# A change to a kernel

A Trainium2 kernel in raw Bass. Each change is traced through the code before it is run; then its result is given, and at the end why.

## The inputs

From the reference program:

~~~python
D_MODEL = 2048
BATCH = 1
SEQ = 512
DEPTH = 1
D_MIX = D_MODEL
NSA_HEADS = 8
NSA_KV_HEADS = 2
NSA_GROUP = NSA_HEADS // NSA_KV_HEADS
NSA_HEAD_DIM = 128
NSA_WIDTH = NSA_HEADS * NSA_HEAD_DIM
NSA_KV_WIDTH = NSA_KV_HEADS * NSA_HEAD_DIM
CMP_BLOCK = 32
CMP_STRIDE = 16
SLC_BLOCK = 64
SLC_TOP_N = 16
WINDOW = 512
SLC_QBLK = 64
WIN_QBLK = 128
RWKV_WIDTH = D_MIX - NSA_WIDTH
RWKV_HEAD_DIM = 64
RWKV_HEADS = RWKV_WIDTH // RWKV_HEAD_DIM
DECAY_LORA = 64
AAA_LORA = 64
SHIFT_COLS = 3 * RWKV_WIDTH + DECAY_LORA + AAA_LORA
NUM_BUCKETS = 32
MAX_DISTANCE = 1024
NORM_EPS = 1e-6
RWKV_GN_EPS = 64e-5
COL_Q = NSA_WIDTH
COL_KV = 6 * NSA_KV_WIDTH
COL_GATE = 3 * NSA_HEADS
COL_ZA = NSA_WIDTH
COL_ZB = RWKV_WIDTH
IN_COLS = COL_Q + COL_KV + COL_GATE + COL_ZA + SHIFT_COLS + COL_ZB
DEPTH_2 = 2
CHUNK = 64
Q_BLOCK = 128
N_MIXERS = 2
EPS = 1e-6
A_HEADS = 16
A_NOPE = 128
A_ROPE = 64
A_QK = A_NOPE + A_ROPE
A_V = 128
A_Q_LORA = 512
A_KV_LORA = 512
A_WIDTH = A_HEADS * A_V
def setup_inputs(seed=0):
    out = dict(first_inputs(seed))
    for name, value in second_inputs(seed + 1).items():
        if name != "x":
            out[name + "_2"] = value
    return out
def setup_inputs(seed=0):
    import zlib
    import numpy as np
    out = dict(_drawn_inputs(seed))
    spreads = {}
    factors = {'cmp_pos_k': 8.0,
     'rwkv_ln_b': 3.672,
     'a_norm_2': 8.0,
     'a_q_norm_2': 8.0,
     'a_kv_norm_2': 8.0,
     'a_q_gain_2': 8.0,
     'a_k_gain_2': 8.0,
     'b_norm_2': 4.89,
     'b_q_gain_2': 8.0,
     'b_k_gain_2': 8.0,
     'b_lambda_q2_2': 36.07,
     'b_lambda_k2_2': 9.693,
     'b_subln_2': 178.058,
     'b_lambda_q1_2': 2.824,
     'b_lambda_k1_2': 5.071}
    for name, (base, spread) in spreads.items():
        noise = np.random.default_rng([zlib.crc32(name.encode()), seed]).standard_normal(out[name].shape)
        drawn = base * np.exp(spread * noise) if base else spread * noise
        out[name] = __import__('jax').numpy.asarray(drawn.astype(out[name].dtype))
    for name, factor in factors.items():
        out[name] = (out[name] * factor).astype(out[name].dtype)
    return out
~~~

## The kernel

This version passes the check below. Parts that the changes do not touch are left out, as marked.

~~~python
from contextlib import ExitStack, contextmanager
import numpy as np
import concourse.bass as bass
from concourse import mybir
F32 = mybir.dt.float32
F32R = mybir.dt.float32r
I32 = mybir.dt.int32
ALU = mybir.AluOpType
ACT = mybir.ActivationFunctionType
AX = mybir.AxisListType.X
P = 128
T = 512
TB = T // P
# ... lines 14 to 17 left out
EPS = 1e-6
# ... lines 19 to 32 left out
NGATE = 24
AH, AV = 16, 128
# ... lines 35 to 49 left out
    at, out = 0, {}
# ... lines 51 to 59 left out
        at, w = cols[name]
# ... lines 61 to 102 left out
    for base, rows in ((0, ROWS0), (P, ROWS1)):
        at = base
# ... lines 105 to 129 left out
        at = [aligned(nc)]
# ... lines 131 to 147 left out
        at = aligned(nc)
# ... lines 149 to 151 left out
        at = aligned(nc)
# ... lines 153 to 202 left out
        at, n = self.cc[name]
# ... lines 204 to 207 left out
        at, out = 0, []
# ... lines 209 to 224 left out
        at = 0
# ... lines 226 to 243 left out
def start(k, st, res_out):
# ... lines 245 to 248 left out
    rows = ra.rearrange("p (b n) -> p b n", n=P)
# ... lines 250 to 269 left out
    with k.block() as block:
        @block.sync
        def _(sp):
# ... lines 273 to 276 left out
            def part(n):
                r, b, cc, src = parts[n]
                m, w = src.shape
                sp.dma_start(rows[r:r + m, b, cc:cc + w], src).then_inc(r_in, 16)
# ... lines 281 to 303 left out
        def _(pool):
            nc.gpsimd.memset(EPSC, EPS).then_inc(eps_set, 1)
# ... lines 306 to 407 left out
    def add(self, w, c0, k0, nk, width=P):
# ... lines 409 to 427 left out
        at = 0
# ... lines 429 to 443 left out
    def matmuls(self, pe, n, bank, xh, xl, k0, start, stop, part=None, parts=2):
# ... lines 445 to 482 left out
    def tokens(self, pe, n, bank, blocks, xh, xl, k0, start=True, stop=True):
# ... lines 484 to 522 left out
        self.at = [0, 0, at]
# ... lines 524 to 539 left out
def nsa(k, st, tiles, ntile, res_out):
# ... lines 541 to 549 left out
    FB = VTF[:, 0:T + P]
    KK = room.tiles(4).rearrange("p (r g) t -> p r g t", r=2)
    KV = [room.tiles(3), room.tiles(3)]
    HL, Q = KV[0][:, 0:2, :], KV[1][:, 0:2, :]
# ... lines 554 to 558 left out
        at = l // STRIDE
        return KV[n].rearrange("p g (s i) -> p g s i", i=T // STRIDE)[:, :, l % STRIDE, at:at + NCMP]
    Z, EV, S = room.tiles(2), room.tiles(2), room.tiles(3)
# ... lines 562 to 606 left out
    with k.block() as block:
# ... lines 608 to 684 left out
        def _(pe):
# ... lines 686 to 722 left out
            def turned_values(n):
# ... lines 724 to 729 left out
                rows = NGATE if n == 4 else P
# ... lines 731 to 854 left out
        def _(dve):
            V = nc.vector
            TTn, STT, TS = V.tensor_tensor, V.scalar_tensor_tensor, V.tensor_scalar
# ... lines 858 to 910 left out
            def hidden(n):
# ... lines 912 to 919 left out
                STT(out=HB, in0=B[4][:, 0:NG], scalar=CST, in1=SIGM, op0=ALU.add, op1=ALU.mult).then_inc(hb, 1)
# ... lines 921 to 934 left out
            def bias(n):
# ... lines 936 to 945 left out
                STT(out=S[:, j, 0:w], in0=B[n % 2][:, 0:w], scalar=SCALE, in1=bb, op0=ALU.mult, op1=ALU.add).then_inc(s_b, 1)
# ... lines 947 to 949 left out
                TS(MX[:, 4 + j:5 + j], MX[:, j:j + 1], MAX_FLOOR, None, ALU.min).then_inc(s_max, 1)
            def scale(n):
                h, (br, tb), w, j = n // NI, br_tb(n), wid(n), n % 3
                dve.wait_ge(s_exp, n + 1)
                TS(MX[:, 12 + j:13 + j], MX[:, 8 + j:9 + j], 1e-30, None, ALU.max).then_inc(s_sum, 1)
# ... lines 955 to 960 left out
                TS(S[:, j, 0:w], S[:, j, 0:w], MX[:, 20 + j:21 + j], None, ALU.mult).then_inc(s_p, 1)
# ... lines 962 to 1010 left out
    def wait(self, eng, i, *steps):
        for s in steps if i >= 0 else ():
            e, name = s.split(".")
            eng.wait_ge(self.sem[e], i * self.n[e] + self.order[e][name])
    def did(self, instruction, e, name):
        assert self.order[e][name] == self.next[e] % self.n[e] + 1, (e, name, self.next[e] % self.n[e])
        self.next[e] += 1
        instruction.then_inc(self.sem[e], 1)
def rwkv(k, st, tiles, first, OU):
# ... lines 1020 to 1028 left out
    AR = k.STG
# ... lines 1030 to 1039 left out
    SQ = take(T)
# ... lines 1041 to 1046 left out
    RQ = take(4 * 2 * TB).rearrange("p (n b e) -> p n b e", n=4, e=2)
# ... lines 1048 to 1058 left out
    N = Marks(k, "rwkvp",
              pe=["zw", "za", "ss", "rk", "tV", "tB", "tK", "tA", "bs"],
              act=["sgw", "sqk", "sga", "root", "rb", "ew", "ewi", "ewp", "am", "tokV", "tokB", "tokK", "tokA"],
              dve=["z0", "dr", "mr", "dk", "mk", "dv", "mv", "nmax", "nrec", "scan", "lp", "kn", "ba", "bt", "kp", "kt", "at", "rt", "bo", "wc", "bon"])
    G = Marks(k, "rwkvg", pe=["g0", "g1", "lm", "g2", "g3"], act=["gf0", "gf1"], dve=["gb0", "gb1", "t0a0", "t0a1", "gb2", "gb3", "tt0a", "t0b"])
    S = Marks(k, "rwkvs",
              pool=[f"lot{l}" for l in levels],
              pe=[f"{x}{h}{l}" for l in levels[:-1] for x in "xt" for h in halves] + ["uv"] + [f"{x}{h}{NL - 1}" for x in "xt" for h in halves] + ["pt0", "pt1", "gt", "h", "y", "q"] + [f"s{c}" for c in range(1, NCH - 1)] + ["yf"],
              act=[f"xc{h}{l}" for l in levels for h in halves] + ["uvc", "ptc0", "ptc1"],
              dve=[f"{x}{h}{l}" for l in levels[:-1] for h in halves for x in ("ta", "tb")] + [f"tb{h}{NL - 1}" for h in halves] + ["gti0", "gti1", "hb0", "hb1"] + [f"su{c}" for c in range(1, 4)] + ["qt0", "qt1"] + [f"su{c}" for c in range(4, NCH - 1)])
# ... lines 1069 to 1102 left out
    def rows(e):
        return slice(64 * e, 64 * e + 64)
# ... lines 1105 to 1114 left out
    with k.block() as block:
        @block.sync
        def _(sp):
            def load(i):
# ... lines 1119 to 1124 left out
                for e, w in ((0, "rwkv_w2"), (1, "rwkv_a2")):
                    sp.dma_start(W2[rows(e), :], d[w][0, :, i * P:(i + 1) * P]).then_inc(ld, 16)
# ... lines 1127 to 1196 left out
        def _(pe):
# ... lines 1198 to 1314 left out
            def sums(i, l):
                for h in halves:
                    S.wait(pe, i, f"act.xc{h}{l}")
                    if l > 1:
                        S.wait(pe, i, f"dve.tb{h}{l - 1}")
                    for c in range(HC):
                        for p in halves:
                            last = mm(B[2 + h][rows(p), tok(c)], X[rows(p), HC * h + c, :], TT[rows(p), h, 1, c, :], start=True, stop=True)
                        for p in halves if l < NL - 1 else ():
                            last = mm(B[h][rows(1 - p), tok(HC + c)], TT[rows(p), h, 1, c, :], X[rows(p), HC * h + c, :], start=True, stop=True)
                    S.did(last, "pe", f"t{h}{l}")
            def value_scores(i):
# ... lines 1327 to 1331 left out
                S.did(each(range(NCH), lambda c, e: mm(B[7][rows(e), tok(c)], GB[rows(e), c, 2, :], TOK[rows(e), V_, c, :], start=True, stop=True)), "pe", "uv")
            def solved(i):
                S.wait(pe, i, "act.uvc")
                N.wait(pe, i, "act.tokA")
                for h in halves:
                    S.wait(pe, i, f"dve.tb{h}{NL - 1}")
                    S.did(each(range(HC), lambda c, e: mm(B[h][rows(e), blk(c)], TT[rows(e), h, 1, c, :], TOK[rows(e), 0:2, HC * h + c, :], start=True, stop=True)), "pe", f"pt{h}")
            def increments(i):
                S.wait(pe, i, "act.ptc0", "act.ptc1", f"dve.tb1{NL - 1}")
                S.did(crossed(range(TB), lambda c2, e, p: mm(B[2 + p][rows(e), tok(c2)], P1TA[rows(p), 2 * c2 + e, 1, :], TOK[rows(p), B_, 2 * c2 + e, :], start=True, stop=True)), "pe", "gt")
                for c2 in range(TB):
                    crossed((c2,), lambda c2, e, p: mm(B[p][rows(e), tok(c2)], TOK[rows(p), K_, 2 * c2 + e, :], TOK[rows(p), V_, 2 * c2 + e, :], start=True, stop=False))
                    last = crossed((c2,), lambda c2, e, p: mm(B[p][rows(e), tok(c2)], TOK[rows(p), B_, 2 * c2 + e, :], P1TA[rows(p), 2 * c2 + e, 0, :], start=False, stop=True))
                S.did(last, "pe", "h")
            def outputs(i):
# ... lines 1347 to 1351 left out
                for c2 in range(TB):
                    crossed((c2,), lambda c2, e, p: mm(out_bank(i, p)[rows(e), tok(2 * c2 + p)], P1TA[rows(p), 2 * c2 + e, 0, :], GB[rows(p), 2 * c2 + e, 1, :], start=(c2 == 0), stop=False))
                    last = crossed((c2,), lambda c2, e, p: mm(out_bank(i, p)[rows(e), tok(2 * c2 + p)], TOK[rows(p), V_, 2 * c2 + e, :], GB[rows(p), 2 * c2 + e, 3, :], start=False, stop=False))
                S.did(last, "pe", "y")
            def queries_solved(i):
                S.wait(pe, i, "dve.gti0", "dve.gti1")
                S.did(crossed(range(TB), lambda c2, e, p: mm(B[2 + p][rows(e), tok(TB + c2)], P1TA[rows(p), 2 * c2 + e, 1, :], GB[rows(p), 2 * c2 + e, 1, :], start=True, stop=True)), "pe", "q")
            def state(i, c):
# ... lines 1360 to 1364 left out
                for e in heads:
                    last = mm(B[1][rows(e), 0:CH], GTI[rows(e), c, :], prev[rows(e), :], start=True, stop=True)
                S.did(last, "pe", f"s{c}")
            def from_state(i):
                S.wait(pe, i, "dve.qt0", "dve.qt1", f"dve.su{NCH - 2}")
                for c in range(1, NCH):
                    for e in heads:
                        state = HB[rows(e), 0, :] if c == 1 else ST[rows(e), c, :]
                        last = mm(out_bank(i, c % 2)[rows(e), tok(c)], state, QT[rows(e), tok(c)], start=False, stop=(c >= NCH - 2))
# ... lines 1374 to 1382 left out
            def variances(i):
                E.wait(pe, i, "act.sqy")
                for b in range(TB):
                    last = mm(B[5][:, 2 * b:2 * b + 2], SQ[:, blk(b)], C("cmask"), start=True, stop=True)
# ... lines 1387 to 1421 left out
            for i in range(NPAIR):
                more, tail = i + 1 < NPAIR, i > 0
                fill(i, "start")
                for l in levels:
                    products(i, l)
                    fill(i, f"x{l}")
                    sums(i, l)
# ... lines 1429 to 1481 left out
        def _(act):
# ... lines 1483 to 1537 left out
            def out_squares(i):
# ... lines 1539 to 1542 left out
                E.did(A(SQ, B[7][:, :], ACT.Square), "act", "sqy")
# ... lines 1544 to 1550 left out
            def high(i):
                E.wait(act, i, "dve.yz")
                if i < NPAIR - KEPT:
                    E.wait(act, i, "pe.vt")
                    x = r32(SQ)
# ... lines 1556 to 1643 left out
        def _(dve):
            V = nc.vector
            TTn, STT, TS = V.tensor_tensor, V.scalar_tensor_tensor, V.tensor_scalar
# ... lines 1647 to 1650 left out
            STT(out=TW, in0=M[:, 0, :], scalar=k.prm("mu", 24), in1=WA[:, 1:T + 1], op0=ALU.mult, op1=ALU.add).then_inc(w_m, 1)
            TS(OMK, k.PRM[:, PC["k_a"]:PC["k_a"] + NPAIR], -1.0, 1.0, ALU.mult, ALU.add).then_inc(w_m, 1)
# ... lines 1653 to 1657 left out
            def mixed(i, n):
# ... lines 1659 to 1669 left out
                N.did(STT(out=M[:, n, :], in0=DT, scalar=k.prm("mu", i + mu), in1=IN[:, n, 1:T + 1], op0=ALU.mult, op1=ALU.add), "dve", "m" + x)
            def key_means(i):
                N.wait(dve, i, "pe.ss")
                N.did(TS(RQ[:, 0, :, :], B[6 if i else 5][:, 0:2 * TB].rearrange("p (b e) -> p b e", e=2), 1e-24, None, ALU.max), "dve", "nmax")
# ... lines 1674 to 1681 left out
            def unit_keys(i):
                N.wait(dve, i, "pe.rk")
                N.did(STT(out=KK, in0=M[:, 1, :], scalar=k.prm("k_k", i), in1=B[7][:, :], op0=ALU.mult, op1=ALU.mult), "dve", "kn")
# ... lines 1685 to 1696 left out
            def removals(i):
# ... lines 1698 to 1700 left out
                N.did(STT(out=AR[:, 0, :], in0=KK, scalar=-1.0, in1=EWP, op0=ALU.mult, op1=ALU.mult), "dve", "at")
# ... lines 1702 to 1705 left out
            def bonus(i):
                N.wait(dve, i, "dve.at")
                N.did(STT(out=EWP, in0=M[:, 0, :], scalar=k.prm("r_k", i), in1=M[:, 1, :], op0=ALU.mult, op1=ALU.mult), "dve", "bo")
# ... lines 1709 to 1758 left out
            def state(i, c):
# ... lines 1760 to 1762 left out
                S.did(STT(out=ST[:, c + 1, :], in0=B[1][:, 0:CH], scalar=WC2[i % 2][:, c:c + 1], in1=HB[:, c, :], op0=ALU.mult, op1=ALU.add), "dve", f"su{c}")
            def out_means(i):
                E.wait(dve, i, "pe.var")
                E.did(TS(RQ[:, 2, :, :], B[5][:, 0:2 * TB].rearrange("p (b e) -> p b e", e=2), 1.0 / 64, GN_EPS, ALU.mult, ALU.add), "dve", "ve")
# ... lines 1767 to 1769 left out
            def out_normed(i):
                E.wait(dve, i, "pe.vt")
                E.did(STT(out=Y, in0=Y, scalar=k.prm("ln_w", i), in1=root_bank(i)[:, :], op0=ALU.mult, op1=ALU.mult), "dve", "yn")
            def out_bonus(i):
                E.wait(dve, i, "dve.yn")
                E.did(STT(out=Y, in0=Y, scalar=k.prm("ln_b", i), in1=BON2[i % 2], op0=ALU.add, op1=ALU.add), "dve", "yb")
# ... lines 1776 to 1779 left out
            def low(i):
                E.wait(dve, i, "act.xh")
                hi, lo = (SQ, r32(Z)) if i < NPAIR - KEPT else (f32(k.XH[:, i + NPAIR, :]), k.XL[:, i + NPAIR, :])
# ... lines 1783 to 1975 left out
def mixed_out(k, st, OU, angles, YL):
    nc = k.nc
    Y = k.AR[:, 8 * T:24 * T].rearrange("p (c t) -> p c t", t=T)
    SQ, ACC = k.STG, k.AR[:, 30 * T:31 * T]
# ... lines 1980 to 1989 left out
    with k.block() as block:
# ... lines 1991 to 1998 left out
        def _(pe):
# ... lines 2000 to 2008 left out
            for j, x in enumerate((ACC, SQ[:, 1, :])):
# ... lines 2010 to 2017 left out
            for b in range(TB):
                nc.tensor.transpose(RSB[:, b * P:(b + 1) * P], SQ[:, 0, b * P:(b + 1) * P], k.c("ident"))
            pe.wait_ge(m_evac, KT)
        @block.scalar
        def _(act):
            nc.scalar.activation(k.XH[:, KT - 1, :], YL, ACT.Copy).then_inc(m_hi, 1)
            st.split_high(act, W0 + 5)
            for n in range(KT):
# ... lines 2026 to 2033 left out
                nc.scalar.activation(SQ[:, n % 2, :], Y[:, n, :] if n < KT - 1 else OUTB[n % 4][:, :], ACT.Square).then_inc(m_sq, 1)
# ... lines 2035 to 2043 left out
        def _(pool):
            for n in range(KT - 1):
                pool.wait_ge(m_sq, n + 1)
                if n == 0:
                    nc.gpsimd.tensor_copy(ACC, SQ[:, 0, :]).then_inc(m_acc, 1)
                else:
                    pool.wait_ge(m_acc, n)
                    nc.gpsimd.tensor_tensor(ACC, ACC, SQ[:, n % 2, :], ALU.add).then_inc(m_acc, 1)
        @block.vector
        def _(dve):
            nc.vector.memset(EPSC, EPS).then_inc(m_eps, 1)
# ... lines 2055 to 2081 left out
            nc.vector.tensor_copy(SQ[:, 0, :].rearrange("p (b t) -> p b t", t=P), RT4.unsqueeze(2).broadcast_to([P, TB, P])).then_inc(m_diag, 1)
            st.split_low(dve, OU[KT - 1, 1] + 4)
def latent_units(st, w, wq, wkv, w_out):
# ... lines 2085 to 2091 left out
    NP = AH // 2
# ... lines 2093 to 2106 left out
    for i in range(1, NP):
# ... lines 2108 to 2112 left out
    VU[NP - 1] = kv_unit(NP - 1, P)
# ... lines 2114 to 2116 left out
def latent(k, st, units, res_out):
# ... lines 2118 to 2120 left out
    NP = AH // 2
    QK = AV + 64
# ... lines 2123 to 2137 left out
    SQ, SWS = tiles(3), take(T)
# ... lines 2139 to 2145 left out
    RM, RS, RQ, KS = take(24, 1), take(16, 1), [take(8, 1), take(8, 1)], take(8, 1)
# ... lines 2147 to 2153 left out
    XO = {1: (k.XHT[8:], k.XLT[8:]), 0: (CH_, CL)}
    RT = [COS, SIN] + [DM[:, b, :] for b in range(TB)]
    SQO, ACC = k.STG, KPR
    NHI = [k.XHT[c] for c in range(8)] + [k.XLT[c] for c in range(8)]
    NLO = [k.ARR[:, c, :] for c in range(KT)]
    SB, TBK, OB, FB, MB = B[0:2], B[2:4], B[4], B[5:7], B[7]
    OBK = (MB, FB[0], FB[1])
    TURNED, COLS = (MB, SB[0]), KPR[:, 0:TB * KT]
    AU, KU, QRU, QNU, VU, OU = units
# ... lines 2163 to 2172 stand in the diff
    R = Marks(k, "mlat", dve=[f"{x}{u}{e}" for u in steps for e in heads for x in "rp"], pe=[f"t{u}{e}" for u in steps for e in heads], act=[f"c{u}{e}" for u in steps for e in heads])
    for i in range(NP):
        st.by[KU[i]] = lambda eng, i=i: N.wait(eng, i, "pe.k1")
        st.by[QRU[i]] = lambda eng, i=i: N.wait(eng, i, "pe.qr")
        st.by[QNU[i]] = lambda eng, i=i: N.wait(eng, i, "pe.qn1")
        st.by[VU[i]] = lambda eng, i=i: V_.wait(eng, i, "pe.b")
    O = Marks(k, "mlao", pe=["v0", "v1"], dve=["o0", "o1", "lo"], act=["hi"])
    kp_q, kp_s, kp_m, kp_c, gk = (k.sem("kpe_" + x) for x in ("square", "step", "mul", "sums", "gains"))
# ... lines 2181 to 2194 left out
    def rows(e):
        return slice(64 * e, 64 * e + 64)
# ... lines 2197 to 2202 left out
    def spilled(i):
        return 4 <= i < NP - 2
    NSPILL = NP - 6
    with k.block() as block:
        @block.sync
        def _(sp):
# ... lines 2209 to 2225 left out
            def back():
                V_.wait(sp, NP - 1, "pe.b")
# ... lines 2228 to 2230 left out
            def residual(n):
# ... lines 2232 to 2234 left out
                elif n == 2:
                    S.wait(sp, NP - 1, "dve.b31")
# ... lines 2237 to 2255 left out
            gate_store(2 * NP - 1)
            gates(0)
            for i in range(NP):
# ... lines 2259 to 2262 left out
                if i + 1 < NP:
                    gates(i + 1)
                st.load(sp, UT + 4 * i + 6)
                if i == NP - 1:
# ... lines 2267 to 2270 left out
            for n in range(KT):
                for m in halves:
                    if UT + 4 * NP + 4 + 2 * n + m < OU[KT - 1, 0] + 5:
                        st.load(sp, UT + 4 * NP + 4 + 2 * n + m)
# ... lines 2275 to 2280 left out
        def _(pe):
            mm = nc.tensor.matmul
            ident = C("ident")
            def key(i, e):
                if i:
                    N.wait(pe, i - 1, f"dve.cq{1 - e}", f"act.sq{1 - e}")
# ... lines 2287 to 2290 left out
            def sums(src, at, n=1):
                for tb in steps:
                    last = mm(MB[:, at + tb * n:at + (tb + 1) * n], src[:, blk(tb)], C("cmask") if n == 2 else C("ones", 0, 1), start=True, stop=True)
                return last
            def keys_turned(i, e):
# ... lines 2296 to 2298 left out
                else:
                    N.wait(pe, i - 1, "dve.meanq")
                    if i == 0:
                        pe.wait_ge(kp_c, 1)
                for tb in steps:
                    last = nc.tensor.transpose(MB[:, blk(tb)], KF[:, e, blk(tb)], ident)
                N.did(last, "pe", f"kt{e}")
            def key_factors(i, e):
# ... lines 2307 to 2309 left out
                for tb in steps:
                    last = nc.tensor.transpose(FB[e][:, blk(tb)], SQ[:, e, blk(tb)], ident)
                N.did(last, "pe", f"rk{e}")
            def rotary(i):
                N.wait(pe, i, "dve.kr0")
                N.did(st.features(pe, QRU[i], FB[0][:, :], 0, CH_, CL, 0), "pe", "qr")
            def query(i, e):
                if e:
                    N.wait(pe, i, "dve.qg", "act.sqr")
# ... lines 2319 to 2329 stand in the diff
            def value(i, j):
                if i + 1 < NP:
                    N.wait(pe, i + 1, f"dve.ck{j}")
                else:
                    N.wait(pe, i, f"dve.cq{1 - j}", f"act.sq{1 - j}")
                V_.did(st.tokens(pe, VU[i], FB[j], (2 * j, 2 * j + 1), CH_, CL, 4), "pe", "ab"[j])
            def scores(i, u):
                if u == 0:
                    if i == 0:
                        pe.wait_ge(a_norm, 8)
                    N.wait(pe, i, "dve.cq1", "pool.krl")
                    W.wait(pe, i, "pool.qrl")
# ... lines 2342 to 2348 left out
                for q, x in ((QRH, KRH), (QRH, KRL), (QRL, KRH)):
                    for e in heads:
                        last = mm(SB[e][:, :], q[rows(e), blk(u)], x[rows(e), :], start=False, stop=(q is QRL))
# ... lines 2352 to 2375 left out
            def out_unit(n, h, part=None):
                if h == 1 and n < 3:
                    if n == 0:
                        N.wait(pe, NP - 1, "dve.meanq")
                        O.wait(pe, 3, "dve.lo")
                    else:
                        V_.wait(pe, NP - 1, f"act.{'ab'[n - 1]}")
# ... lines 2383 to 2386 left out
                elif n == 0 and part == 1:
                    O.wait(pe, NP - 1, "dve.lo")
# ... lines 2389 to 2424 left out
                for b in steps:
                    last = nc.tensor.transpose(SB[x][:, blk(b)], RN[:, blk(b)], ident)
                last.then_inc(a_spread, 1)
            def rotary_key():
                pe.wait_ge(kp_q, 1)
                for tb in steps:
                    last = mm(MB[:, tb:tb + 1], SQ[:, 2, blk(tb)], C("cmask", 0, 1), start=True, stop=True)
                last.then_inc(kp_m, 1)
# ... lines 2433 to 2439 stand in the diff
                tile(t)
                for f in after.get(t, ()):
                    f()
            for i in range(NP):
                q = i + 1
                more = q < NP
                if more:
                    key(q, 0)
# ... lines 2448 to 2467 left out
                    out_unit(1, 1)
                values(i, 0)
                if more:
                    rotary(q)
                turned(i, 2)
                if more:
                    query(q, 0)
                else:
# ... lines 2476 to 2482 stand in the diff
                    query_sums(q, 1)
                    scores(q, 0)
            out_unit(0, 0, 0)
            values(NP - 1, 1)
            for n in (1, 2):
                out_unit(n, 0, 0)
            for n in range(3):
                out_unit(n, 0, 1)
# ... lines 2491 to 2493 left out
            S.wait(pe, NP - 1, "dve.b31")
            pe.wait_ge(o_lo, 8)
            st.matmuls(pe, OU[KT - 1, 0] + 1, SB[0], NHI, NLO, 0, True, False)
        @block.scalar
        def _(act):
            A = nc.scalar.activation
            def key_square(i, e):
                N.wait(act, i, f"pe.kt{e}")
                N.wait(act, i - 1, "pe.qns", "dve.meank")
                for tb in steps:
                    last = A(SQ[:, e, blk(tb)], MB[:, blk(tb)], ACT.Square, accum_out=KS[:, e * TB + tb:e * TB + tb + 1])
# ... lines 2505 to 2511 stand in the diff
                N.did(A(SQ[:, e, :], FB[1 - e][:, :], ACT.Square), "act", f"sq{e}")
            def key_high(i, e):
                N.wait(act, i, f"dve.kg{e}")
                S.wait(act, i - 1, "pe.s3")
                N.did(A(KNH[e], KF[:, e, :], ACT.Copy), "act", f"kh{e}")
            def swapped(x, e):
                r = 64 * e
                A(SWS[r:r + 32, :], x[r + 32:r + 64, :], ACT.Copy, scale=-1.0)
                return A(SWS[r + 32:r + 64, :], x[r:r + 32, :], ACT.Copy)
            def rotary_swap(i):
                N.wait(act, i, "dve.qg")
                W.wait(act, i - 1, "dve.qa")
                swapped(QRF, 0)
                W.did(swapped(QRF, 1), "act", "sw")
# ... lines 2526 to 2529 left out
            def rotary_key_high(i):
                N.wait(act, i, "dve.kr1")
                S.wait(act, i - 1, "pe.s3")
                N.did(A(KRH, KRF, ACT.Copy), "act", "krh")
            def rotary_high(i):
                W.wait(act, i, "dve.qa")
                S.wait(act, i - 1, "pe.s3")
                W.did(A(QRH, QRF, ACT.Copy), "act", "qrh")
            def root(i, x):
                at = 0 if x == "k" else 2 * TB
                N.wait(act, i, "dve.mean" + x)
                N.did(A(RS[:, at:at + 2 * TB], RM[:, at:at + 2 * TB], ACT.Sqrt), "act", "root" + x)
# ... lines 2542 to 2559 left out
            def high(i):
# ... lines 2561 to 2565 left out
                else:
                    if i >= 4:
                        V_.wait(act, NP - 1, "pe.b")
                    x = k.XH[:, slot(i):slot(i) + 2, :] if i < 4 else k.RESR[:, slot(i):slot(i) + 2, :]
                O.did(A(x, Z[i % 2], ACT.Copy), "act", "hi")
            def square(c):
# ... lines 2572 to 2574 left out
                A(SQ[:, c % 3, :], RAW[:, c, :], ACT.Square).then_inc(a_sq, 1)
# ... lines 2576 to 2588 left out
            def rotary_key_square():
                act.wait_ge(a_evac, KPE_TILE + 1)
                act.wait_ge(a_sum, 8)
                A(SQ[:, 2, :], KPR, ACT.Square).then_inc(kp_q, 1)
# ... lines 2593 to 2631 left out
            for i in range(NP):
                q = i + 1
                more = q < NP
                exps(i, 0)
                st.split_high(act, UT + 4 * i + 3)
                if 1 <= i < NP - 1:
# ... lines 2638 to 2672 left out
            high(NP - 1)
            last = UT + 4 * NP + 3
            for n in range(KT):
                for u in range(last, OU[n, 0] + 4):
                    st.split_high(act, u)
                last = max(last, OU[n, 0] + 4)
                act.wait_ge(o_evac, n + 1)
                if n >= 2:
                    act.wait_ge(o_acc, n - 1)
                A(SQO[:, n % 2, :], RT[n % 6], ACT.Square).then_inc(o_sq, 1)
                A(NHI[n], RT[n % 6], ACT.Copy, scale=k.prm("b_norm", n)).then_inc(o_hi, 1)
# ... lines 2684 to 2689 stand in the diff
                    pool.wait_ge(a_spread, x)
                Pt(RN, SQ[:, 4 * x % 3, :], SQ[:, (4 * x + 1) % 3, :], ALU.add).then_inc(a_sum, 2)
                for c in (4 * x + 2, 4 * x + 3):
                    pool.wait_ge(a_sum, c)
                    pool.wait_ge(a_sq, c + 1)
                    Pt(RN, RN, SQ[:, c % 3, :], ALU.add).then_inc(a_sum, 1)
            for i in range(NP):
                for e in heads:
                    N.wait(pool, i, f"act.kh{e}")
                    S.wait(pool, i - 1, "pe.s3")
# ... lines 2700 to 2707 stand in the diff
                    nc.gpsimd.tensor_copy(ACC, SQO[:, 0, :]).then_inc(o_acc, 1)
                else:
                    pool.wait_ge(o_acc, n)
                    nc.gpsimd.tensor_tensor(ACC, ACC, SQO[:, n % 2, :], ALU.add).then_inc(o_acc, 1)
        @block.vector
        def _(dve):
            V = nc.vector
            TTn, STT, TS = V.tensor_tensor, V.scalar_tensor_tensor, V.tensor_scalar
            def do(name, ins):
                N.did(ins, "dve", name)
            def key_copy(i, e):
                N.wait(dve, i, f"pe.k{e}")
                N.wait(dve, i - 1, f"pool.kl{e}")
                do(f"ck{e}", V.tensor_copy(KF[:, e, :], FB[e][:, :]))
            def query_copy(i, e):
                N.wait(dve, i, f"pe.qn{e}")
                S.wait(dve, i - 1, "pe.s3")
                do(f"cqh{e}", V.tensor_copy(QNH[e], FB[1 - e][:, :]))
                N.wait(dve, i, f"dve.cqh{e}")
                do(f"cq{e}", TTn(QNL[e], FB[1 - e][:, :], f32(QNH[e]), ALU.subtract))
            def key_means(i):
                N.wait(dve, i, "act.sk1")
                kpc = KPC.unsqueeze(1).broadcast_to([P, 2, TB])
                do("meank", STT(out=RM[:, 0:2 * TB].rearrange("p (e b) -> p e b", e=2), in0=KS.rearrange("p (e b) -> p e b", e=2), scalar=1.0 / QK, in1=kpc, op0=ALU.mult, op1=ALU.add))
            def key_diagonals(i):
                N.wait(dve, i, "act.rootk")
                do("reck", V.reciprocal(RS[:, 0:2 * TB], RS[:, 0:2 * TB]))
                N.wait(dve, i, "dve.reck")
                for e in heads:
                    r = RS[:, e * TB:(e + 1) * TB].unsqueeze(2).broadcast_to([P, TB, P])
                    do(f"dg{e}", V.tensor_copy(SQ[:, e, :].rearrange("p (b t) -> p b t", t=P), r))
            def keys(i):
                N.wait(dve, i - 1, "pool.krl")
                for e in heads:
                    N.wait(dve, i, f"pe.rk{e}")
                    x = KF[:, e, :]
                    do(f"kg{e}", STT(out=x, in0=x, scalar=GK, in1=FB[e][:, :], op0=ALU.mult, op1=ALU.mult))
                    do(f"kr{e}", TTn(KRF[rows(e), :], KPR[rows(e), :], FB[e][rows(e), :], ALU.mult))
            def rotary_gain(i):
                N.wait(dve, i, "pe.qr")
                W.wait(dve, i - 1, "pool.qrl")
                do("qg", TS(QRF, FB[0][:, :], k.prm("q_gain", 1), None, ALU.mult))
            def rotary_turn(i):
                x = QRF
                W.wait(dve, i, "act.sw")
                W.did(TTn(SWS, SWS, SIN, ALU.mult), "dve", "sws")
                W.did(TTn(x, x, COS, ALU.mult), "dve", "qc")
                W.wait(dve, i, "dve.qc")
# ... lines 2756 to 2764 stand in the diff
                do("rq", TS(RQ[i % 2], RS[:, 2 * TB:4 * TB], QK ** -0.5, None, ALU.mult))
            def bias(i, u):
                S.wait(dve, i, f"pe.s{u}")
                N.wait(dve, i, "dve.rq")
                for e in heads:
                    j = 2 * (u % 2) + e
                    x = S_[:, u % 2, e, :]
                    if u < 2:
# ... lines 2773 to 2776 left out
                    S.did(STT(out=x, in0=SB[e][:, :], scalar=RQ[i % 2][:, c:c + 1], in1=DM[:, u, :], op0=ALU.mult, op1=ALU.add), "dve", f"b{u}{e}")
                    S.wait(dve, i, f"dve.b{u}{e}")
                    S.did(V.tensor_reduce(MX[:, j:j + 1], x, AX, ALU.max, negate=True), "dve", f"m{u}{e}")
            def scale(i, u):
                for e in heads:
# ... lines 2782 to 2786 left out
                    R.did(TS(x, x, MX[:, 8 + j:9 + j], None, ALU.mult), "dve", f"p{u}{e}")
# ... lines 2788 to 2806 left out
            def out_low(n):
                dve.wait_ge(o_hi, n + 1)
                STT(out=NLO[n], in0=RT[n % 6], scalar=k.prm("b_norm", n), in1=f32(NHI[n]), op0=ALU.mult, op1=ALU.subtract).then_inc(o_lo, 1)
# ... lines 2810 to 2820 left out
            def residual(n):
                STT(out=Y[:, n, :], in0=Y[:, n, :], scalar=k.prm("post_g", n), in1=OB[:, :], op0=ALU.mult, op1=ALU.mult).then_inc(h_y, 1)
# ... lines 2823 to 2825 left out
            def residual_low(n):
                dve.wait_ge(h_hi, n + 1)
                STT(out=k.XLT[n], in0=k.RES[:, n, :], scalar=k.prm("a_norm", n), in1=f32(k.XHT[n]), op0=ALU.mult, op1=ALU.subtract).then_inc(h_lo, 1)
            def row_mean():
                dve.wait_ge(h_sq, KT)
                V.tensor_reduce(RM[:, 0:TB], COLS.rearrange("p (b c) -> p b c", c=KT), AX, ALU.add).then_inc(h_stat, 1)
                dve.wait_ge(h_stat, 1)
                TS(RS[:, 0:TB], RM[:, 0:TB], 1.0 / D, EPS, ALU.mult, ALU.add).then_inc(h_mean, 1)
# ... lines 2834 to 2842 left out
            def latent_factor(x):
                dve.wait_ge(a_col, x + 1)
                TS(RS[:, 0:TB], SB[x][:, 0:TB], 1.0 / A_LORA, EPS, ALU.mult, ALU.add).then_inc(a_mean, 1)
# ... lines 2846 to 2849 left out
            def normed(x):
                dve.wait_ge(a_spread, x + 1)
                for c in range(4 * x, 4 * x + 4):
                    STT(out=RAW[:, c, :], in0=RAW[:, c, :], scalar=k.prm(("q_norm", "kv_norm")[x], c % 4), in1=SB[x][:, :], op0=ALU.mult, op1=ALU.mult).then_inc(a_norm, 1)
# ... lines 2854 to 2857 left out
            def rotary_key_gain():
                dve.wait_ge(kp_q, 1)
                TS(KPR, KPR, k.prm("k_gain", 1), None, ALU.mult).then_inc(kp_s, 1)
            def rotary_key():
                dve.wait_ge(kp_m, 2)
                TS(KPC, MB[:, 0:TB], 1.0 / QK, EPS, ALU.mult, ALU.add).then_inc(kp_c, 1)
# ... lines 2864 to 2907 left out
            for i in range(NP):
                q = i + 1
                more = q < NP
# ... lines 2911 to 2920 left out
                if 1 <= i < NP - 1:
# ... lines 2922 to 2951 left out
            output(NP - 1, 1)
            low(NP - 1)
            last = UT + 4 * NP + 3
# ... lines 2955 to 2978 left out
def layer3(k, st, units, carry):
# ... lines 2980 to 2983 left out
    XH, XL, ACC = carry
# ... lines 2985 to 3008 left out
    SQ, HL = tiles(2, 2), tiles(4, 2)
    SQH, SQL, TMH, TML = k.STGR, k.SQR, k.EXTR[:, 1, :], k.EXTR[:, 0, :]
    RB, RS = ACC, k.AR[:, 31 * T:32 * T]
    o[2], ends[2] = 32 * T, ARENA
    RQM, QS, RQ, MX, LM = take(16, 2), take(8, 2), [take(8, 2), take(8, 2)], take(36, 2), take(8, 2)
# ... lines 3014 to 3022 left out
    FB, SB, TBK, OB, MB = B[0:2], B[2:4], B[4], B[5:7], B[7]
    OUB = [*FB, *OB, MB]
# ... lines 3025 to 3057 left out
    with k.block() as block:
# ... lines 3059 to 3102 left out
        def _(pe):
# ... lines 3104 to 3142 left out
            def out_sums(b):
# ... lines 3144 to 3149 left out
                if b < BH - 2:
                    pe.wait_ge(g_olo, b + 1)
                    mm(MB[:, :], k.ONESR[:, :], TMH, start=True, stop=False)
                    mm(MB[:, :], k.ONESR[:, :], TML, start=False, stop=True).then_inc(p_osq, 1)
                    return
                pe.wait_ge(a_os, 2 * b + 2)
                for j in HALF:
                    last = mm(MB[:, :], C("ones"), TM[:, j, :], start=(j == 0), stop=(j == 1))
                last.then_inc(p_osq, 1)
            def queries_turned(p, c):
# ... lines 3160 to 3164 left out
                for b in range(TB):
                    last = nc.tensor.transpose(MB[:, blk(b)], QF[:, c, blk(b)], C("ident"))
# ... lines 3167 to 3215 left out
            for p in range(BH):
# ... lines 3217 to 3220 left out
                if p == 0:
                    pe.wait_ge(v_lam, 3)
                    mm(MB[:, 0:2], C("ones"), LM[:, 0:2], start=True, stop=True).then_inc(p_lam, 1)
# ... lines 3224 to 3282 left out
        def _(pool):
            Pt = nc.gpsimd.tensor_tensor
            def out_squares(b):
                pool.wait_ge(a_os, 2 * b + 2)
                Pt(TM[:, 0, :], TM[:, 0, :], TM[:, 1, :], ALU.add).then_inc(g_os, 1)
# ... lines 3288 to 3290 left out
                Pt(TML, TM[:, 0, :], f32(TMH), ALU.subtract).then_inc(g_olo, 1)
            for p in range(BH):
                if p >= 2:
                    out_squares(p - 2)
                for c in HALF:
                    pool.wait_ge(a_sqhi, 2 * p + c + 1)
                    Pt(SQL[:, c, :], SQ[:, c, :], f32(SQH[:, c, :]), ALU.subtract).then_inc(g_sqlo, 1)
        @block.scalar
        def _(act):
# ... lines 3300 to 3314 left out
            def query_squares(p, c):
# ... lines 3316 to 3319 left out
                for b in range(TB):
                    last = Ac(SQ[:, c, blk(b)], MB[:, blk(b)], ACT.Square, accum_out=QS[:, c * TB + b:c * TB + b + 1])
                last.then_inc(a_qs, 1)
            def key_square(p, c):
                act.wait_ge(v_evac, evacs(p, 2 + c))
                act.wait_ge(a_qs, 2 * p + c + 1)
                Ac(SQ[:, c, :], KF[:, c, :], ACT.Square).then_inc(a_sq, 1)
            def square_high(p, c):
# ... lines 3328 to 3330 left out
                Ac(SQH[:, c, :], SQ[:, c, :], ACT.Copy).then_inc(a_sqhi, 1)
# ... lines 3332 to 3343 left out
            def root(p):
# ... lines 3345 to 3348 left out
                for c in HALF:
                    act.wait_ge(p_rk, 2 * p + c + 1)
                    Ac(SQ[:, c, :], OB[c][:, :], ACT.Sqrt, scale=1.0 / HD, bias=LM[:, 6:7]).then_inc(a_kroot, 1)
# ... lines 3352 to 3362 left out
            def out_root(b):
                act.wait_ge(p_osq, b + 1)
                Ac(RS, MB[:, :], ACT.Sqrt, scale=1.0 / (2 * HD), bias=LM[:, 6:7]).then_inc(a_oroot, 1)
# ... lines 3366 to 3384 left out
            for p in range(BH):
# ... lines 3386 to 3393 left out
                if p == 0:
                    act.wait_ge(p_lam, 1)
                    Ac(LM[:, 2:4], MB[:, 0:2], ACT.Exp).then_inc(a_lam, 1)
# ... lines 3397 to 3472 left out
        def _(dve):
            V = nc.vector
            TTn, STT, TS = V.tensor_tensor, V.scalar_tensor_tensor, V.tensor_scalar
            for j in HALF:
                TTn(LM[:, j:j + 1], k.prm("lam", 2 * j), k.prm("lam", 2 * j + 1), ALU.mult).then_inc(v_lam, 1)
            V.memset(LM[:, 6:7], EPS).then_inc(v_lam, 1)
            TTn(LM[:, 7:8], k.prm("bq_gain"), k.prm("bk_gain"), ALU.mult).then_inc(v_lam, 1)
            def lam():
# ... lines 3481 to 3483 left out
                TS(LM[:, 5:6], LM[:, 4:5], -LAM_INIT, None, ALU.add).then_inc(v_lam, 1)
                dve.wait_ge(v_lam, 6)
            def distances():
                npos = [0]
                def do(ins):
                    npos[0] += 1
                    ins.then_inc(pos_s, 1)
                    dve.wait_ge(pos_s, npos[0])
                dve.wait_ge(pos_in, 32)
                do(V.tensor_copy(PF, PI))
                do(V.tensor_copy(PQF, PQI))
                do(TS(CI, PI, 6, None, ALU.arith_shift_right))
                do(TS(CQI, PQI, 6, None, ALU.arith_shift_right))
                do(V.tensor_copy(CF, CI))
                do(V.tensor_copy(CQF, CQI))
                for tb in range(TB):
                    do(TS(DM[:, tb, :], PF, PQF[:, tb:tb + 1], None, ALU.subtract))
                    do(TS(ANG, DM[:, tb, :], -1.0, None, ALU.mult))
                    do(TTn(DM[:, tb, :], DM[:, tb, :], ANG, ALU.max))
                    do(TS(ANG, CF, CQF[:, tb:tb + 1], BIG, ALU.is_gt, ALU.mult))
                    do(TTn(DM[:, tb, :], DM[:, tb, :], ANG, ALU.add))
            def row_norm():
                dve.wait_ge(p_rs, 2)
                TS(RB, OB[0][:, :], 1.0 / D, EPS, ALU.mult, ALU.add).then_inc(v_rs, 1)
                TS(RC, OB[1][:, 0:TB], 1.0 / D, EPS, ALU.mult, ALU.add).then_inc(v_rs, 1)
# ... lines 3509 to 3512 left out
            def evac(p, i):
                c = i % 2
                if i in (4, 5):
# ... lines 3516 to 3519 left out
                    for j in HALF:
                        b = 2 * c + j
                        TS(high[:, j, :], FB[c][:, 2 * P * j:2 * P * j + 2 * P], RC[:, b:b + 1], None, ALU.mult).then_inc(v_vhi, 1)
                    for j in HALF:
                        b = 2 * c + j
                        dve.wait_ge(v_vhi, 4 * p + b + 1)
                        last = STT(out=low[:, j, :], in0=FB[c][:, 2 * P * j:2 * P * j + 2 * P], scalar=RC[:, b:b + 1], in1=f32(high[:, j, :]), op0=ALU.mult, op1=ALU.subtract)
# ... lines 3527 to 3540 left out
            def bias(a, u):
# ... lines 3542 to 3546 left out
                for c in HALF:
                    dve.wait_ge(p_scores, 2 * g + c + 1)
                    STT(out=place(a, u)[:, c, :], in0=SB[c][:, :], scalar=RQ[a % 2][:, c * TB + u:c * TB + u + 1], in1=DM[:, u, :], op0=ALU.mult, op1=ALU.subtract).then_inc(v_bias, 1)
# ... lines 3550 to 3554 left out
                TS(MX[:, 6 + j:8 + j], MX[:, j:j + 2], slope(a), None, ALU.mult).then_inc(v_nmax, 1)
            def difference(a, u):
# ... lines 3557 to 3563 left out
                TS(x, x, MX[:, 18 + j:19 + j], None, ALU.mult).then_inc(v_pa, 1)
                dve.wait_ge(v_rec, 2 * g + 2)
                dve.wait_ge(v_pa, g + 1)
                STT(out=x, in0=place(a, u)[:, 1, :], scalar=MX[:, 24 + j:25 + j], in1=x, op0=ALU.mult, op1=ALU.add).then_inc(v_prob, 1)
            def factors(p):
# ... lines 3569 to 3571 left out
                TS(RQ[p % 2], RQM[:, 0:NS], HD ** -0.5 / slope(p), None, ALU.mult).then_inc(v_rqx, 1)
            def key_recip(p, c):
                dve.wait_ge(a_kroot, 2 * p + c + 1)
                V.reciprocal(SQ[:, c, :], SQ[:, c, :]).then_inc(v_dg, 1)
            def keys(p):
                for c in HALF:
                    dve.wait_ge(v_dg, 2 * p + c + 1)
                    x = KF[:, c, :]
                    STT(out=x, in0=x, scalar=LM[:, 7:8], in1=SQ[:, c, :], op0=ALU.mult, op1=ALU.mult).then_inc(v_key, 1)
# ... lines 3581 to 3591 left out
            def output(b):
# ... lines 3593 to 3596 left out
                for j in HALF:
                    STT(out=TM[:, j, :], in0=ob(b)[j][:, :], scalar=k.prm("subln", j), in1=RS, op0=ALU.mult, op1=ALU.mult).then_inc(v_o, 1)
                for j in HALF:
                    dve.wait_ge(v_o, 2 * b + j + 1)
                    STT(out=TM[:, j, :], in0=TM[:, j, :], scalar=1.0 - LAM_INIT, in1=Z[b % 2][:, j, :], op0=ALU.mult, op1=ALU.mult).then_inc(v_oz, 1)
# ... lines 3602 to 3757 left out
~~~

## The check

Each version is built for the chip and then run in the instruction-level simulator with its race detector on. The run must end, and the outputs must be finite and agree with the reference within bounds. A version can fail by a data race, a semaphore race, a deadlock, NaN or inf, wrong values, a read of memory that it has not written, or a refusal by the build. The simulator fills memory that was never written with NaN and refuses most reads of bytes that still belong to an earlier tile.

## Change 1, to the kernel above

~~~diff
--- before.py
+++ after.py
@@ -2163,10 +2163,10 @@
     AT = 25
     UT = KU[1]
     N = Marks(k, "mlap",
-              pe=["k0", "k1", "kt0", "kt1", "rk0", "rk1", "qr", "qn0", "qrs", "qn1", "qns"],
+              pe=["k0", "k1", "kt0", "kt1", "rk0", "rk1", "qr", "qn0", "qn1", "qns"],
               act=["sk0", "sk1", "rootk", "kh0", "kh1", "krh", "sqr", "sq0", "sq1", "rootq"],
-              pool=["kl0", "kl1", "krl"],
-              dve=["ck0", "ck1", "meank", "reck", "dg0", "dg1", "kg0", "kr0", "kg1", "kr1", "qg", "cqh0", "cq0", "cqh1", "cq1", "meanr", "meanq", "recq", "rq"])
+              pool=["kl0", "kl1", "krl", "sa0", "sa1"],
+              dve=["ck0", "ck1", "meank", "reck", "dg0", "dg1", "kg0", "kr0", "kg1", "kr1", "qg", "cqh0", "cq0", "cqh1", "cq1", "meanq", "recq", "rq"])
     W = Marks(k, "mlar", dve=["sws", "qc", "qa"], act=["sw", "qrh"], pool=["qrl"])
     V_ = Marks(k, "mlav", pe=["a", "b"], act=["a", "b"])
     S = Marks(k, "mlas", pe=[f"s{u}" for u in steps], dve=[f"{x}{u}{e}" for u in steps for e in heads for x in "bm"], act=[f"x{u}{e}" for u in steps for e in heads])
@@ -2319,11 +2319,8 @@
                 else:
                     N.wait(pe, i, "dve.kr1")
                 N.did(st.features(pe, QNU[i], FB[1 - e][:, :], e * P, CH_, CL, 0), "pe", f"qn{e}")
-            def rotary_sums(i):
-                N.wait(pe, i, "act.sqr", "act.sk1")
-                N.did(sums(SQ[:, 2, :], 4 * TB, 2), "pe", "qrs")
             def query_sums(i, e):
-                N.wait(pe, i, f"act.sq{e}")
+                N.wait(pe, i, f"pool.sa{e}")
                 last = sums(SQ[:, e, :], (2 + e) * TB)
                 if e:
                     N.did(last, "pe", "qns")
@@ -2433,7 +2430,7 @@
             after = {5: [lambda: latent_sums(0)], 9: [lambda: latent_sums(1)]}
             after.update({11: [rotary_key], 13: [lambda: key(0, 0), lambda: key(0, 1)], 14: [lambda: keys_turned(0, 1)],
                           15: [lambda: rotary(0), lambda: query(0, 0)],
-                          16: [lambda: rotary_sums(0), lambda: query(0, 1)], 17: [lambda: query_sums(0, 0), lambda: query_sums(0, 1)],
+                          16: [lambda: query(0, 1)], 17: [lambda: query_sums(0, 0), lambda: query_sums(0, 1)],
                           AT - 1: [lambda: scores(0, 0)]})
             first_tiles()
             for t in range(2, AT):
@@ -2476,7 +2473,6 @@
                     out_unit(2, 1)
                 turned(i, 3)
                 if more:
-                    rotary_sums(q)
                     query(q, 1)
                     query_sums(q, 0)
                     values(i, 1)
@@ -2505,7 +2501,7 @@
                 N.did(last, "act", f"sk{e}")
             def rotary_square(i):
                 N.wait(act, i, "dve.qg")
-                N.wait(act, i - 1, "pe.qrs")
+                N.wait(act, i - 1, "pool.sa0", "pool.sa1")
                 N.did(A(SQ[:, 2, :], FB[0][:, :], ACT.Square), "act", "sqr")
             def query_square(i, e):
                 N.wait(act, i, f"dve.cq{e}", f"pe.rk{e}")
@@ -2684,6 +2680,10 @@
         @block.gpsimd
         def _(pool):
             Pt = nc.gpsimd.tensor_tensor
+            def rotary_added(i, e):
+                N.wait(pool, i, "act.sqr", f"act.sq{e}")
+                x = SQ[rows(e), e, :]
+                N.did(Pt(x, x, SQ[rows(e), 2, :], ALU.add), "pool", f"sa{e}")
             for x in halves:
                 pool.wait_ge(a_sq, 4 * x + 2)
                 if x:
@@ -2700,8 +2700,10 @@
                     N.did(Pt(KNL[e], KF[:, e, :], f32(KNH[e]), ALU.subtract), "pool", f"kl{e}")
                 N.wait(pool, i, "act.krh")
                 N.did(Pt(KRL, KRF, f32(KRH), ALU.subtract), "pool", "krl")
+                rotary_added(i, 0)
                 W.wait(pool, i, "act.qrh")
                 W.did(Pt(QRL, QRF, f32(QRH), ALU.subtract), "pool", "qrl")
+                rotary_added(i, 1)
             for n in range(KT):
                 pool.wait_ge(o_sq, n + 1)
                 if n == 0:
@@ -2756,9 +2758,7 @@
                 W.did(TTn(x, x, SWS, ALU.add), "dve", "qa")
             def query_factors(i):
                 N.wait(dve, i, "pe.qns")
-                do("meanr", TS(RM[:, 4 * TB:6 * TB], MB[:, 4 * TB:6 * TB], 1.0 / QK, EPS, ALU.mult, ALU.add))
-                N.wait(dve, i, "dve.meanr")
-                do("meanq", STT(out=RM[:, 2 * TB:4 * TB].rearrange("p (e b) -> p e b", e=2), in0=MB[:, 2 * TB:4 * TB].rearrange("p (e b) -> p e b", e=2), scalar=1.0 / QK, in1=RM[:, 4 * TB:6 * TB].rearrange("p (b e) -> p e b", e=2), op0=ALU.mult, op1=ALU.add))
+                do("meanq", TS(RM[:, 2 * TB:4 * TB], MB[:, 2 * TB:4 * TB], 1.0 / QK, EPS, ALU.mult, ALU.add))
                 N.wait(dve, i, "act.rootq")
                 do("recq", V.reciprocal(RS[:, 2 * TB:4 * TB], RS[:, 2 * TB:4 * TB]))
                 N.wait(dve, i, "dve.recq")
~~~

### Trace

**1. The hunks in order.**
- H1: marks `N` lose `pe.qrs` and `dve.meanr`, gain `pool.sa0`, `pool.sa1`. Counts per pair: pe 10, pool 5, dve 18.
- H2: `rotary_sums` goes, with `N.wait(pe, i, "act.sqr", "act.sk1")` and its write of `MB[:, 16:24]`. `query_sums` waits on `pool.sa{e}`, not `act.sq{e}`.
- H3, H4: both calls of `rotary_sums` go.
- H5: `rotary_square` waits on `pool.sa0`, `pool.sa1` of pair i-1, not `pe.qrs`.
- H6, H7: new `rotary_added` on GpSimd adds `SQ[rows(e), 2, :]` into `SQ[rows(e), e, :]`, called after `krl` and after `qrl`.
- H8: `meanq` becomes one `TS` from `MB[:, 8:16]` into `RM[:, 8:16]`.

**2. Mark order.** `did` asserts the order of the list. The pool loop emits kl0, kl1, krl, sa0, sa1 on `N`; `qrl` belongs to `W`. Targets are `i * 5 + order`: sa0 is 4 and sa1 is 5 for i = 0, 19 and 20 for i = 3, 39 and 40 for i = 7. For i-1 = -1 `wait` emits nothing. PE emits qr, qn0, qn1, qns, as the new list says. No printed line still names `qrs` or `meanr`.

**3. Arithmetic.** `st.features(pe, QRU[i], FB[0]...)` puts features on partitions, and `scores` reads `q[rows(e), blk(u)]`, so head e's 64 rotary features lie on `rows(e)`. Before, `cmask` with n = 2 summed each half into column `16 + 2*tb + e`, and `meanq` formed nope/192 + (rope/192 + EPS). Now `SQ[rows(e), e, :]` holds nope² + rope² on those 64 partitions, the `ones` matmul sums all 128 partitions into column `(2+e)*4 + tb`, and `TS` gives (nope + rope)/192 + EPS in the same (e b) layout. The squared source `FB[0]` is unchanged. The values agree up to rounding.

**4. Legality of the new add.** `SQ` comes from `tiles(3)` and the pool already reads it in `Pt(RN, SQ[...], SQ[...])`, so it is SBUF, which GpSimd may access. Output and both inputs cover the same partitions, 0-63 or 64-127, shape [64, 512]. The output equals the first input exactly. Both inputs are written first: `sqr` writes `SQ[:, 2, :]`, `sq{e}` writes `SQ[:, e, :]`, and `rotary_added` waits on both.

**5. Neighbours on the pool.** sa0 follows `krl` (KRL, KRF, KRH) and precedes `qrl` (QRL, QRF, QRH): no shared bytes. sa1 touches partitions 64-127, sa0 partitions 0-63. The Trainium skill, "GPSIMD Engine Reference", warns that consecutive Pool instructions are no barrier between cores; here no core reads what another wrote. The last early `RN` add on `SQ` is covered by `act.wait_ge(a_sum, 8)` in `rotary_key_square`, which precedes the pair loop on ACT.

**6. Deadlock.** sa0(i) needs `act.sq0`, which needs `dve.cq0`, `pe.rk0`, hence `pe.qn0`, `dve.kr1`. None of these needs `qrl(i)` or a later pool mark of pair i; `key_copy` and `keys` wait on the pool for i-1 only. sa1(i) stands behind `W.wait(pool, i, "act.qrh")`, which needs `dve.qa(i)`. PE holds at `query_sums(q, 1)` until sa1(q), and `meanq(q)` follows `qns(q)`. A cycle would arise if DVE placed `rotary_turn(q)` after `query_factors(q)`, or if ACT placed `rotary_high(q)` after `root(q, "q")`. The DVE and ACT call orders are left out. `qrh(q)` also waits `S.wait(act, i - 1, "pe.s3")`; the position of `scores(i, 3)` is left out too, though `cqh0(q)` needs the same mark before `sq0(q)`, so it comes earlier. The printed lines show no cycle.

**7. Next writers of `SQ[:, e, :]`.** `key_square(i+1, e)` waits `N.wait(act, i - 1, "pe.qns", "dve.meank")`. `qns(i)` rides on the last matmul of `query_sums(i, 1)`, after PE's waits on sa0(i) and sa1(i). The Trainium skill, "TensorE: Matmul & The Clock Gate", states matmuls end in program order, so both sums are done. `dg{e}` follows through `sk1`, `meank`, `rootk`. For the last pair, PE's wait on sa1(7) ties the pool in.

**8. Next writer of `SQ[:, 2, :]`.** `sqr(i)` waits for both pool readers of pair i-1. For i = 0 the earlier reader is PE's `rotary_key` on `SQ[:, 2, blk(tb)]`; `sqr(0)` waits on `qg(0)`, which waits on `pe.qr(0)`, a matmul issued at tile 15 after tile 11. Ordered.

**9. The lost wait on `act.sk1`.** Could `query_sums` write MB while `key_square` still reads it? PE waits sa{e}(i), after `sq{e}(i)`, which waits on `pe.rk{e}` and `dve.cq{e}`. `rk{e}` transposes the `dg{e}` data, and `dg` follows `rootk`, `meank` and `N.wait(dve, i, "act.sk1")`. The wait lines of `key_factors` are left out, but the DVE route is printed: `cq{e}` comes after `meank` in the `N` list, behind that wait. Closed.

**10. The lost wait on `act.sqr` in PE.** `sqr` reads `FB[0]`; `query(i, 1)` writes `FB[1 - 1]`, the same bank. `N.wait(pe, i, "dve.qg", "act.sqr")` in `query` closes it.

**11. `FB` reuse after `sq{e}`.** PE no longer waits on `act.sq{e}` in `query_sums`, yet `key` (on the pair before) and, in the last pair, `value` wait on `act.sq{1 - e}` themselves.

**12. H8.** `meanq` reads PSUM once, after `pe.qns`. The dropped `N.wait(dve, i, "dve.meanr")` ordered only the removed read of `RM[:, 16:24]`. The write of `RM[:, 8:16]` follows `rootq(i-1)`, awaited by DVE before `recq(i-1)`. `keys_turned` still waits on `dve.meanq` of i-1 before the MB transposes, and `out_unit` on `meanq(7)`. `query_sums(i, 0)` and `(i, 1)` use `start=True` on separate columns with no accumulation, so cleared bits lose no data.

**13. Weighing.** No race, bad read or illegal operand appears in the printed lines. The riskiest new access is the in-place pool write of `SQ[rows(e), e, :]`, closed before by `N.wait(pool, i, "act.sqr", f"act.sq{e}")` and after by `pool.sa{e}` leading to `pe.qns`. The remaining risk is a cycle through `qrh` ahead of sa1 in unseen call orders. The version is expected to pass.

Verdict before the run: it passes the check (chance of passing: 82 in 100).

### Result

The version failed with a data race.

~~~text
RaceCondition: Serialization hazard (Pool instruction with Q7 core 4 reading SBUF partitions 64-79 then Pool instruction with Q7 core 0 reading SBUF partitions 64-79): the earlier instruction is Pool instruction #78 and engine Pool is only synchronized with Pool instructions through #73 when the current instruction issues; two Q7 cores both reading, or both writing, the same 16 SBUF partitions at the same time can corrupt data and hang the Pool engine (seen on trn2 hardware). Make the Pool engine wait for the earlier instruction's completion before it issues the current one.
Earlier instruction:
I-22002 :  PL TensorTensor wait:S[mlar_act]>=2 out=[dt.float32r@ARR_54_set+1024:[[8192, 128], [1, 512]]] in=[dt.float32@AR_set+8192:[[17088, 128], [1, 512]], dt.float32@EXTR_56_set+3072:[[3584, 128], [1, 512]]] op=AluOpType.subtract  update:S[mlar_pool]++1
Current instruction:
I-22005 :  PL TensorTensor wait:S[mlap_act]>=9 out=[dt.float32@AR_set+1104384:[[17088, 64], [1, 512]]] in=[dt.float32@AR_set+1104384:[[17088, 64], [1, 512]], dt.float32@AR_set+1104896:[[17088, 64], [1, 512]]] op=AluOpType.add  update:S[mlap_pool]++1
~~~

## Trying a fix

The message pairs #78, `qrl` of pair 0 on 128 partitions, with the second `rotary_added`: 1104384 = 64 * 17088 + 10752, so that add starts at partition 64. Q7 cores are counted from an operand's start partition, so core 0 serves 64-79 there while core 4 serves them in `qrl`. `rotary_added(i, 1)` waits only on ACT marks, leaving Pool synchronized through #73, so `qrl` may still run. Line `rotary_added(i, 1)` set it off; step 5 looked only for shared data. A wait here must supply the completion of `qrl`, which, with each core in order, also covers `kl0`, `kl1` and `krl`. The first add starts at partition 0 and keeps the mapping. The next `kl0` waits on `pe.s3`, issued after PE awaited `pool.sa1`; the tail's `o_sq` likewise follows it.

~~~diff
--- before.py
+++ after.py
@@ -2704,4 +2704,5 @@
                 W.wait(pool, i, "act.qrh")
                 W.did(Pt(QRL, QRF, f32(QRH), ALU.subtract), "pool", "qrl")
+                W.wait(pool, i, "pool.qrl")
                 rotary_added(i, 1)
             for n in range(KT):
~~~

Pool now waits for `mlar_pool` to reach i + 1 before the add on partitions 64-127, so every earlier full-width Pool instruction is complete. The wait follows its own producer in the queue and adds no mark, so it brings no cycle or count error. What remains is a fault hidden behind the first: in later pairs `sa1` stands behind `qrh`, whose place in the ACT order is left out. That risk is modest. Chance of passing: 87 in 100.

The patched version passed the check.

The run confirms that the completion of `qrl` before the second `rotary_added` clears the hazard in the simulator; the patched version was not run on a chip. The wait cures the fault and gives up only the overlap of those two Pool instructions. That `o_sq` orders the tail rests partly on left-out lines and was stated without a "likely".

## Why change 1 failed

The deciding rule comes from the message: two Q7 cores must not both read, or both write, the same 16 partitions at once, even where the instructions share no bytes. Before the change, the printed Pool instructions of this block took no `rows(e)` slice, so each partition likely kept one core and needed no such wait. The message reports corruption and hangs on trn2.

The trace in hindsight. Step 5 fell short: "here no core reads what another wrote" holds, but the step tested shared bytes and read-after-write only, and did not ask which core serves a partition in each instruction. It paired sa0 with `krl` and `qrl`, and sa1 with sa0, but never sa1 with the `qrl` just before it.

Step 4 recorded "0-63 or 64-127" and closed on legality. The printed `rows(e)` is `slice(64 * e, 64 * e + 64)`, so `SQ[rows(1), 1, :]` and `SQ[rows(1), 2, :]` are the only printed Pool operands of this block that start above partition 0, and `rotary_added` has no `pool.` wait. That showed the pair before the run, given the message's rule.

Step 13's statement that no race appears in the printed lines is wrong. The counts of steps 1 and 2 recount correctly. The cycle through `qrh` suspected in steps 6 and 13 did not occur: the patched version keeps that order and ran to the end in the simulator.

To carry over. When a change adds a GpSimd instruction whose operands start at another partition than those of its Pool neighbours, check for a wait, direct or through other engines, or an explicit drain, that orders it on completion with the Pool instructions before and after it in which another core reads the same 16 partitions that it reads, or another core writes the same 16 partitions that it writes, even where no bytes are shared.
